# A change to a kernel

A Trainium2 kernel in raw Bass. Each change is traced through the code before it is run; then its result is given, and at the end why.

## The inputs

From the reference program:

~~~python
D_MODEL = 1024
BATCH = 1
SEQ = 512
DEPTH = 2
DEC_BATCH = 1
DEC_SEQ = 32
PAST_LEN = 1024
CHUNK = 64
N_A_LAYERS = DEPTH // 2
N_B_LAYERS = DEPTH - N_A_LAYERS
POOL_WINDOWS = (2, 4, 8, 16)
N_POOL_GROUPS = len(POOL_WINDOWS)
POOL_GROUP_DIM = D_MODEL // N_POOL_GROUPS
POOL_BUF = max(POOL_WINDOWS) - 1
N_HEADS = 16
HEAD_DIM = D_MODEL // N_HEADS
KV_WIDTH = N_HEADS * HEAD_DIM
ATTN_SCALE = HEAD_DIM ** -0.5
QBLOCK = 128
FORGET_BIAS = 2.0
N_EXPERTS = 16
N_EXPERT_GROUPS = 4
EXPERTS_PER_GROUP = N_EXPERTS // N_EXPERT_GROUPS
TOP_K = 2
D_EXPERT = D_MODEL // 2
EPS = 1e-6
NEG_INF = -1e30
kernel_name = 'yoco_pool_fox_moe_stream_step'
_drawn_inputs = setup_inputs
def setup_inputs(seed: int = 0) -> dict:
    key = jax.random.key(seed)
    ks = jax.random.split(key, 32)
    def nrm(k, shape, s):
        return s * jax.random.normal(k, shape, jnp.float32)
    return {
        'x_prompt': nrm(ks[0], (BATCH, SEQ, D_MODEL), 1.0),
        'x_sample': nrm(ks[1], (DEC_BATCH, DEC_SEQ, D_MODEL), 1.0),
        'cache_pool': nrm(ks[2], (N_A_LAYERS, DEC_BATCH, POOL_BUF, D_MODEL), 1.0),
        'cache_k': nrm(ks[3], (DEC_BATCH, PAST_LEN, N_HEADS, HEAD_DIM), 1.0),
        'cache_v': nrm(ks[4], (DEC_BATCH, PAST_LEN, N_HEADS, HEAD_DIM), 1.0),
        'cache_logf': jax.nn.log_sigmoid(FORGET_BIAS + nrm(ks[5], (DEC_BATCH, PAST_LEN, N_HEADS), 0.5)),
        'c_prompt': nrm(ks[6], (BATCH, D_MODEL), 1.0),
        'c_sample': nrm(ks[7], (DEC_BATCH, D_MODEL), 1.0),
        'ada_w': nrm(ks[8], (DEPTH, D_MODEL, 6 * D_MODEL), 0.5 * D_MODEL ** -0.5),
        'ada_b': nrm(ks[9], (DEPTH, 6 * D_MODEL), 0.02),
        'norm_g': 1.0 + nrm(ks[10], (DEPTH, 2, D_MODEL), 0.02),
        'w_pool': nrm(ks[11], (N_A_LAYERS, N_POOL_GROUPS, POOL_GROUP_DIM, POOL_GROUP_DIM), POOL_GROUP_DIM ** -0.5),
        'pool_scale': 1.0 + nrm(ks[12], (N_A_LAYERS, D_MODEL), 0.1),
        'kv_ada_w': nrm(ks[13], (D_MODEL, 2 * D_MODEL), 0.5 * D_MODEL ** -0.5),
        'kv_ada_b': nrm(ks[14], (2 * D_MODEL,), 0.02),
        'kv_norm': 1.0 + nrm(ks[15], (D_MODEL,), 0.02),
        'w_kvf': nrm(ks[16], (D_MODEL, 2 * KV_WIDTH + N_HEADS), D_MODEL ** -0.5),
        'b_f': FORGET_BIAS + nrm(ks[17], (N_HEADS,), 0.5),
        'k_norm': 1.0 + nrm(ks[18], (HEAD_DIM,), 0.02),
        'w_q': nrm(ks[19], (N_B_LAYERS, D_MODEL, KV_WIDTH), D_MODEL ** -0.5),
        'q_norm': 1.0 + nrm(ks[20], (N_B_LAYERS, HEAD_DIM), 0.02),
        'w_o': nrm(ks[21], (N_B_LAYERS, KV_WIDTH, D_MODEL), KV_WIDTH ** -0.5),
        'w_router': nrm(ks[22], (D_MODEL, N_EXPERTS), D_MODEL ** -0.5),
        'b_router': nrm(ks[23], (N_EXPERTS,), 0.01),
        'w_gate': nrm(ks[24], (DEPTH, N_EXPERTS, D_MODEL, D_EXPERT), D_MODEL ** -0.5),
        'w_up': nrm(ks[25], (DEPTH, N_EXPERTS, D_MODEL, D_EXPERT), D_MODEL ** -0.5),
        'w_down': nrm(ks[26], (DEPTH, N_EXPERTS, D_EXPERT, D_MODEL), D_EXPERT ** -0.5),
    }
def setup_inputs(seed=0):
    import zlib
    import numpy as np
    out = dict(_drawn_inputs(seed))
    spreads = {}
    factors = {'cache_logf': 8.0, 'k_norm': 2.834, 'q_norm': 8.0}
    for name, (base, spread) in spreads.items():
        noise = np.random.default_rng([zlib.crc32(name.encode()), seed]).standard_normal(out[name].shape)
        drawn = base * np.exp(spread * noise) if base else spread * noise
        out[name] = jnp.asarray(drawn.astype(out[name].dtype))
    for name, factor in factors.items():
        out[name] = (out[name] * factor).astype(out[name].dtype)
    return out
~~~

## The kernel

This version passes the check below. Parts that the changes do not touch are left out, as marked.

~~~python
import concourse.bass as bass
from concourse import mybir
from contextlib import ExitStack
def bass_yoco_stream_step(
    nc, x_prompt, x_sample, cache_pool, cache_k, cache_v, cache_logf, c_prompt, c_sample,
    ada_w, ada_b, norm_g, w_pool, pool_scale, kv_ada_w, kv_ada_b, kv_norm, w_kvf, b_f,
    k_norm, w_q, q_norm, w_o, w_router, b_router, w_gate, w_up, w_down,
    y_prompt, y_sample, pool_prompt, k_prompt, v_prompt, logf_prompt,
    pool_sample, k_sample, v_sample, logf_sample,
):
    fp32, bf16, i32 = mybir.dt.float32, mybir.dt.bfloat16, mybir.dt.int32
    ALU, ACT, AX = mybir.AluOpType, mybir.ActivationFunctionType, mybir.AxisListType
    P = 128
    D = x_prompt.shape[2]
    SEQ, DEC = x_prompt.shape[1], x_sample.shape[1]
    PAST = cache_k.shape[1]
    NH, HD = cache_k.shape[2], cache_k.shape[3]
    NE = w_router.shape[1]
# ... lines 19 to 24 left out
    EPS, NEG = 1e-6, -1e30
    KC = D // P
    KE = DE // P
    TP = SEQ // P
    TS = TP
    NT = TP + 1
    TOK = SEQ + DEC
    NPAIR = NH // 2
    CT = PAST // P
    NF = TP + CT + 1
    SCALE = HD ** -0.5
    rows = [P] * TP + [DEC]
    col = [t * P for t in range(NT)]
    NASSIGN = 2 * TOK
    NOV = NASSIGN // P
    XROWS = NASSIGN + P
    YROWS = NE * P + NOV * P
    ada_d = nc.dram_tensor("ada_d", (2, 14 * D), fp32, kind="Internal").ap()
    xs_d = nc.dram_tensor("xs_d", (XROWS, D), fp32, kind="Internal").ap()
    ys_d = nc.dram_tensor("ys_d", (YROWS, D), fp32, kind="Internal").ap()
    f_d = nc.dram_tensor("f_d", (NF * NH, P), fp32, kind="Internal").ap()
# ... lines 46 to 54 left out
    proj_src = ([kvf_v[:, :, 512 * c:512 * (c + 1)] for c in range(4)]
# ... lines 56 to 60 left out
    G_SLOT, U_SLOT, D_SLOT = 0, 2, 4
    NPE = NE // 2
# ... lines 63 to 69 stand in the diff
        def sb(name, shape, dt=fp32):
            return ctx.enter_context(nc.sbuf_tensor(name, shape, dt))
        def sem(name):
            return ctx.enter_context(nc.semaphore(name))
        x = sb("x", [P, NT, D])
        h = sb("h", [P, NT, D])
        hT_raw = sb("hT_raw", [P, KC * TOK])
        ring = sb("ring", [P, 6, 4096])
        mod = sb("mod", [P, 3, 2, D])
        gainb = sb("gainb", [P, D])
        hT = hT_raw[:, :].rearrange("p (k t) -> p k t", k=KC)
        partT = hT_raw[:, 0:TOK]
# ... lines 82 to 85 left out
        hf = h[:, :, :].rearrange("p t d -> p (t d)")
# ... lines 87 to 92 left out
        rf = ring[:, :, :].rearrange("p s n -> p (s n)")
        kk = rf[:, 8192:8192 + NT * D].rearrange("p (t d) -> p t d", t=NT)
# ... lines 95 to 115 stand in the diff
        smask = sb("smask", [P, DEC])
# ... lines 117 to 124 left out
        cs = sb("cs", [P, 2, KC])
# ... lines 126 to 128 left out
        eps = sb("eps", [P, 1])
# ... lines 130 to 132 left out
        knb = sb("knb", [P, HD])
        qnb = sb("qnb", [P, HD])
# ... lines 135 to 174 left out
        ss = bandf[:, 1024:1024 + NT * NH].rearrange("p (t n) -> p t n", t=NT)
# ... lines 176 to 179 left out
        pb = [ctx.enter_context(nc.psum_tensor(f"pb{i}", [P, 512], fp32)) for i in range(8)]
# ... lines 181 to 185 left out
        slot_loaded = [sem(f"slot{i}_loaded") for i in range(6)]
        unit_used = sem("unit_used")
# ... lines 188 to 193 stand in the diff
        bias_loaded = [sem(f"adab{i}_loaded") for i in range(2)]
        ada_staged = sem("ada_staged")
        ada_stored = [sem(f"ada{i}_stored") for i in range(7)]
        ab_loaded = sem("ab_loaded")
        a_ready = sem("a_ready")
        g_loaded = sem("g_loaded")
# ... lines 200 to 206 stand in the diff
        root_ready = sem("root_ready")
# ... lines 208 to 214 left out
        tr_act = sem("tr_act")
        tr_dve = sem("tr_dve")
        logits_done = sem("logits_done")
# ... lines 218 to 232 left out
        proj_done = sem("proj_done")
        proj_act = sem("proj_act")
        proj_dve = sem("proj_dve")
        f_done = sem("f_done")
        part_done = sem("part_done")
        part_copied = sem("part_copied")
# ... lines 239 to 249 left out
        nfb_loaded = sem("nfb_loaded")
        kv_out = sem("kv_out")
        qk_ss = sem("qk_ss")
        qk_root = sem("qk_root")
        qk_ready = sem("qk_ready")
# ... lines 255 to 304 left out
        def bc(ap, n, axis):
            a = ap.unsqueeze(axis)
            shape = list(a.shape)
            shape[axis] = n
            return a.to_broadcast(shape)
        block = ctx.enter_context(nc.Block())
        STAGES = [(0, 1, norm_g[0, 0]), (3, 4, norm_g[0, 1]), (6, 7, kv_norm), (8, 9, norm_g[1, 0]),
# ... lines 312 to 317 left out
        def _(sp):
            def load(slot, src):
                dst = ring[:, slot, :]
                if len(src.shape) == 3:
                    dst = dst.rearrange("p (k n) -> p k n", k=src.shape[1])
                sp.dma_start(dst, src).then_inc(slot_loaded[slot], 16)
# ... lines 324 to 336 left out
            def experts(layer):
# ... lines 338 to 341 left out
                def first(kind, e):
                    view, slot = {"g": (wg_v, G_SLOT + e), "u": (wu_v, U_SLOT + e), "d": (wd_v, D_SLOT + e)}[kind]
# ... lines 344 to 350 stand in the diff
                    load(slot, w(view, e))
                def turn(e, par):
                    sp.wait_ge(E.gate, e + (e0 - 1))
                    load(G_SLOT + par, w(wg_v, e))
                    sp.wait_ge(E.down, 2 * e + (2 * e0 - 4))
# ... lines 356 to 362 stand in the diff
                    first(kind, int(e))
# ... lines 364 to 392 left out
            sp.wait_ge(proj_dve, 2 * NT)
            sp.dma_start(v_prompt[0].rearrange("(t p) h d -> p t (h d)", p=P), vv[:, 0:TP, :]).then_inc(kv_out, 16)
            sp.dma_start(v_sample[0].rearrange("p h d -> p (h d)"), vv[0:DEC, TS, :]).then_inc(kv_out, 16)
            sp.wait_ge(lf_ready, 1)
            sp.dma_start(logf_prompt[0].rearrange("(t p) h -> p t h", p=P), LF[:, 0:TP, :]).then_inc(kv_out, 16)
            sp.dma_start(logf_sample[0], LF[0:DEC, NF - 1, :]).then_inc(kv_out, 16)
            sp.wait_ge(qk_ready, NT)
            sp.dma_start(k_prompt[0].rearrange("(t p) h d -> p t (h d)", p=P), kk[:, 0:TP, :]).then_inc(kv_out, 16)
# ... lines 401 to 407 stand in the diff
                dst = y_prompt[0, t * P:(t + 1) * P, :] if t < TP else y_sample[0]
                sp.dma_start(dst, x[0:rows[t], t, :]).then_inc(out_stored, 16)
            sp.wait_ge(kv_out, 16 * 6)
# ... lines 411 to 413 left out
        def _(pool):
            g = nc.gpsimd
            count = [0]
            def link(ins):
                count[0] += 1
                ins.then_inc(chain_p, 1)
                pool.wait_ge(chain_p, count[0])
# ... lines 421 to 458 left out
            def load_ab(m):
                shift, scale, gain = STAGES[m]
# ... lines 461 to 472 left out
            def load_g(i):
# ... lines 474 to 477 left out
                g.dma_start(mod[:, 2, 0, :], ada_d[0:1, v * D:(v + 1) * D].to_broadcast([P, D])).then_inc(g_loaded, 16)
                g.dma_start(mod[0:DEC, 2, 1, :], ada_d[1:2, v * D:(v + 1) * D].to_broadcast([DEC, D])).then_inc(g_loaded, 16)
            load_ab(0)
            load_g(0)
            pool.wait_ge(a_ready, 1)
# ... lines 483 to 495 stand in the diff
                            out=xs_d[:, :], out_offset=bass.IndirectOffsetOnAxis(ap=posi[0:rows[t], 0, r, t:t + 1], axis=0),
                            in_=h[0:rows[t], t, :], in_offset=None).then_inc(scattered, 16)
# ... lines 498 to 507 left out
                def step(e, par, more):
# ... lines 509 to 514 left out
                    dst = ys_d[row:row + P, :] if isinstance(e, int) else ys_d[bass.ds(row, P), :]
                    g.dma_start(dst, ysb[:, par, :]).then_inc(y_stored[par], 16)
# ... lines 517 to 527 stand in the diff
                        g.dma_start(xg[:, 0, :], xs_d[bass.ds(off, P), :]).then_inc(ov_x[layer], 16)
                        pool.wait_ge(ov_act[layer], 4 * j + 4)
                        pool.wait_ge(ov_dve[layer], 3 * j + 3)
                        g.dma_start(ys_d[bass.ds(j * P + NE * P, P), :], ysb[:, 0, :]).then_inc(ov_y[layer], 16)
                        pool.wait_ge(ov_y[layer], 16 * j + 16)
                for t in range(NT):
                    for r in range(2):
                        g.indirect_dma_start(
                            out=yg[0:rows[t], t, r, :], out_offset=None, in_=ys_d[:, :],
                            in_offset=bass.IndirectOffsetOnAxis(ap=posi[0:rows[t], 1, r, t:t + 1], axis=0),
                        ).then_inc(yg_loaded[t], 16)
# ... lines 539 to 549 stand in the diff
            for gi in range(4):
                if gi == 1:
                    pool.wait_ge(at_o, TP * NH)
# ... lines 553 to 556 left out
                g.dma_start(cv[b], cvv[gi]).then_inc(sa_loaded[b], 16)
                for j in range(4):
                    src = fv[gi, j, TP:NF, :].unsqueeze(0)
# ... lines 560 to 567 left out
        def _(pe):
            T = nc.tensor
            def ada(grp, units=range(4)):
                bank = pb[grp % 2]
                if grp >= 2 and units[0] == 0:
                    pe.wait_ge(ada_staged, grp - 1)
                for u in units:
                    n = 4 * grp + u
                    pe.wait_ge(slot_loaded[ada_slot[n]], 16 * (n // 6 + 1))
                    w = ring[:, ada_slot[n], :].rearrange("p (k j n) -> p k j n", k=2, j=4)
                    for k in range(2):
                        for j in range(4):
                            last = T.matmul(bank[32 * j:32 * j + 32, :], cT[:, 2 * u + k, :], w[:, k, j, :],
                                            start=(u == 0 and k == 0), stop=(u == 3 and k == 1),
                                            tile_position=(0, 32 * j))
                    last.then_inc(unit_used, 1)
            def transposes(src, idx, srcready, half_cols, tiles=range(NT)):
                for t in tiles:
                    srcready(t)
                    for b in range(2):
                        s = idx * NT + t
                        if s:
                            pe.wait_ge((tr_act, tr_dve)[b], s)
                        for c in range(4):
                            last = T.transpose(pb[2 + b][:, c * P:c * P + rows[t]], half_cols(src, t, 4 * b + c),
                                               ident[0:rows[t], 0:rows[t]])
                        last.then_inc(tr_done, 1)
            def by_stride(src, t, k):
                return src[0:rows[t], t, k:D:KC]
            def by_chunk(src, t, k):
# ... lines 598 to 604 stand in the diff
                            k = j * KC // 4 + i
                            last = T.matmul(bank[32 * j:32 * j + 32, 0:n], wrf[:, k, :, :].rearrange("p a e -> p (a e)"),
                                            hT[:, k, c0:c0 + n], start=(i == 0), stop=(i == KC // 4 - 1),
                                            tile_position=(0, 32 * j))
# ... lines 609 to 615 stand in the diff
                for t in range(NT) if layer == 0 else range(TP - 1, NT):
                    h_transposed(6 * layer, 4 * layer or 1, t)
# ... lines 618 to 624 stand in the diff
                T.matmul(pb[6][:, 128:128 + NT * NE], tri_s[:, :], m, start=True, stop=True)
                T.matmul(pb[7][:, 128:128 + NT * NE], ones[:, :], m, start=True, stop=True).then_inc(rank_done, 1)
            def pe_tx(S, i, b, par):
                for half, done in enumerate((S.xt_act, S.xt_dve)):
                    if not (isinstance(i, int) and i + b == 0):
                        pe.wait_ge(done, i + b)
# ... lines 631 to 751 left out
            for t in range(NT):
# ... lines 753 to 755 left out
                for b in range(2):
# ... lines 757 to 763 left out
                                            start=(k == 0), stop=(k == 1))
# ... lines 765 to 816 stand in the diff
            with pe.Fori(0, NPAIR) as j:
# ... lines 818 to 831 left out
                def turn(n):
# ... lines 833 to 858 left out
            with pe.Fori(0, 2) as gp:
                for par in range(2):
# ... lines 861 to 880 left out
                    T.transpose(pb[2][0:DEC, 0:P], Ss[:, PAST:SK], ident[:, :]).then_inc(sa_t, 1)
# ... lines 882 to 887 left out
            transposes(oo, 5, lambda t: None, by_stride)
# ... lines 889 to 902 stand in the diff
            route(1)
            ranks(1)
            experts(1)
        @block.scalar
        def _(act):
# ... lines 908 to 917 left out
            def load_bias(grp):
                src = (ada_b[0], grp * 2048) if grp < 3 else (kv_ada_b, 0) if grp == 3 else (ada_b[1], (grp - 4) * 2048)
                if grp >= 2:
                    act.wait_ge(ada_staged, grp - 1)
                for s in range(2):
                    A.dma_start(adab[s:P:32, grp % 2, :],
                                src[0][src[1]:src[1] + 2048].rearrange("(j n) -> j n", j=4)).then_inc(bias_loaded[grp % 2], 16)
            def store_ada(grp):
                act.wait_ge(ada_staged, grp + 1)
                for s in range(2):
                    A.dma_start(ada_d[s, grp * 2048:(grp + 1) * 2048].rearrange("(j n) -> j n", j=4),
                                stage[s:P:32, grp % 2, :]).then_inc(ada_stored[grp], 16)
# ... lines 930 to 940 left out
            def copy_transposed(idx, dst, tiles=range(NT)):
                for t in tiles:
                    act.wait_ge(tr_done, 2 * (idx * NT + t) + 1)
                    A.activation(dst[:, 0:4, col[t]:col[t] + rows[t]],
                                 pb[2][:, :].rearrange("p (c t) -> p c t", c=4)[:, :, 0:rows[t]],
                                 ACT.Copy).then_inc(tr_act, 1)
# ... lines 947 to 963 left out
            for t in range(NT):
                for b in range(2):
# ... lines 966 to 968 left out
                    A.activation(diffT[:, 4 * b:4 * b + 4, 0:rows[t]],
                                 pb[2 + b][:, :].rearrange("p (c t) -> p c t", c=4)[:, :, 0:rows[t]],
                                 ACT.Copy).then_inc(mix_diffT, 1)
                if t:
                    root_of_mixed(t - 1)
# ... lines 974 to 988 stand in the diff
                e0 = layer * NE
                def copy_x(S, i, b, par, with_wait=True):
# ... lines 991 to 993 left out
                    A.activation(xgT[:, par, 0:4, :], pb[0][:, :].rearrange("p (c t) -> p c t", c=4),
                                 ACT.Copy).then_inc(S.xt_act, 1)
# ... lines 996 to 1036 left out
                for t in range(NT):
                    act.wait_ge(yg_loaded[t], 32 * (layer + 1))
                    A.activation(yg[0:rows[t], t, 0, :], yg[0:rows[t], t, 0, :], ACT.Copy,
                                 scale=wts[0:rows[t], 0, t:t + 1]).then_inc(yg_scaled, 1)
                    if layer == 0:
                        if t >= 2:
                            copy_transposed(1, hT, [t - 2])
                        if t:
# ... lines 1045 to 1050 stand in the diff
            act.wait_ge(combined, NT)
            square_root(3, TS)
            copy_transposed(1, hT, [TP - 1])
            def copy_proj(c, dst):
                u, t = divmod(c, NT)
                act.wait_ge(proj_done, c + 1)
                if t < TP:
                    last = A.activation(dst[u // 2][:, t, 512 * (u % 2):512 * (u % 2) + 512], pb[4 + c % 2][:, :], ACT.Copy)
                else:
                    for j in range(4):
# ... lines 1061 to 1103 stand in the diff
                    A.activation(nfh[:, s, :], nfb[:, bass.ds(2 * j + s, 1), :, :].rearrange("p o t k -> p (o t k)"),
                                 ACT.Copy).then_inc(at_nf, 1)
# ... lines 1106 to 1110 left out
                def out(n):
# ... lines 1112 to 1114 left out
                    A.activation(oo[:, b, bass.ds(j * 2 * HD + s * HD, HD)], pb[6 + n % 2][:, 0:HD], ACT.Copy,
                                 scale=rs[:, n, 1:2]).then_inc(at_o, 1)
# ... lines 1117 to 1151 left out
        def _(dve):
            V = nc.vector
            n_chain = [0]
            def link(ins):
                n_chain[0] += 1
                ins.then_inc(chain_v, 1)
                dve.wait_ge(chain_v, n_chain[0])
# ... lines 1159 to 1165 left out
            def stage_ada(grp):
                if grp >= 2:
                    dve.wait_ge(ada_stored[grp - 2], 32)
                dve.wait_ge(bias_loaded[grp % 2], 32 * (grp // 2 + 1))
                dve.wait_ge(unit_used, 4 * (grp + 1))
                V.tensor_tensor(stage[:, grp % 2, :], pb[grp % 2][:, :], adab[:, grp % 2, :], ALU.add).then_inc(ada_staged, 1)
# ... lines 1172 to 1190 left out
            def norm_tile(m, n_root, t):
                r, s = rows[t], t // TP
                if n_root:
                    dve.wait_ge(root_ready, NT * (n_root - 1) + t + 1)
                    link(V.reciprocal(rstd[0:r, t:t + 1], rstd[0:r, t:t + 1]))
                V.scalar_tensor_tensor(out=h[0:r, t, :], in0=x[0:r, t, :], scalar=rstd[0:r, t:t + 1],
                                       in1=mod[0:r, 0, s, :], op0=ALU.mult, op1=ALU.mult).then_inc(norm_mul, 1)
                dve.wait_ge(norm_mul, NT * m + t + 1)
                V.tensor_tensor(h[0:r, t, :], h[0:r, t, :], mod[0:r, 1, s, :], ALU.add).then_inc(h_ready, 1)
            def copy_transposed(idx, dst, tiles=range(NT)):
                for t in tiles:
                    dve.wait_ge(tr_done, 2 * (idx * NT + t) + 2)
                    V.tensor_copy(dst[:, 4:8, col[t]:col[t] + rows[t]],
                                  pb[3][:, :].rearrange("p (c t) -> p c t", c=4)[:, :, 0:rows[t]]).then_inc(tr_dve, 1)
# ... lines 1205 to 1227 left out
            V.memset(t5[:, 1, :], 0.0).then_inc(g_free, 1)
# ... lines 1229 to 1235 stand in the diff
                link(V.tensor_reduce(out, a, axis=AX.X, op=op))
# ... lines 1237 to 1333 left out
            def experts(layer):
# ... lines 1335 to 1379 left out
                for t in range(NT):
# ... lines 1381 to 1387 left out
                    if layer == 0 and t >= 2:
                        copy_transposed(1, hT, [t - 2])
# ... lines 1390 to 1397 stand in the diff
            V.memset(t5[:, 1, :], 0.0).then_inc(g_free, 1)
            norm_tile(2, 3, TS)
            copy_transposed(1, hT, [TP - 1])
            def copy_proj(c):
                u, t = divmod(c, NT)
                dve.wait_ge(proj_done, c + 1)
                dst = (kk, vv, qq)[u // 2]
                if t < TP:
                    last = V.tensor_copy(dst[:, t, 512 * (u % 2):512 * (u % 2) + 512], pb[4 + c % 2][:, :])
                else:
                    for j in range(4):
# ... lines 1409 to 1434 stand in the diff
            V.tensor_tensor(z[:, 0:TP, :], zp[:, 0:TP, :], bc(bfb[:, :], TP, 1), ALU.add)
            link(V.tensor_tensor(z[0:DEC, TS, :], zp[0:DEC, TS, :], bfb[0:DEC, :], ALU.add))
            V.scalar_tensor_tensor(out=za[:, :, :], in0=z[:, :, :], scalar=-1.0, in1=z[:, :, :],
                                   op0=ALU.mult, op1=ALU.max).then_inc(f_abs, 1)
# ... lines 1439 to 1442 left out
            V.scalar_tensor_tensor(out=LF[0:DEC, NF - 1, :], in0=z[0:DEC, TS, :], scalar=0.0, in1=za[0:DEC, TS, :],
# ... lines 1444 to 1459 stand in the diff
                tt(tF[:, t, :], tF[:, t, :], tF[:, t - 1, :], ALU.add)
# ... lines 1461 to 1463 left out
            link(V.tensor_copy(Fs[:, 0, :], c6[:, 0, :]))
# ... lines 1465 to 1473 stand in the diff
            dve.wait_ge(tr_act, NT * 5)
# ... lines 1475 to 1579 left out
def kernel(**inputs):
# ... lines 1581 to 1591 left out
    B, S, D = shape['x_prompt']
    BD, SD, _ = shape['x_sample']
    LA, _, PB, _ = shape['cache_pool']
    H, HD = shape['cache_k'][2:]
# ... lines 1596 to 1602 left out
~~~

## The check

Each version is built for the chip and then run in the instruction-level simulator with its race detector on. The run must end, and the outputs must be finite and agree with the reference within bounds. A version can fail by a data race, a semaphore race, a deadlock, NaN or inf, wrong values, a read of memory that it has not written, or a refusal by the build. The simulator fills memory that was never written with NaN and refuses most reads of bytes that still belong to an earlier tile.

## Change 1, to the kernel above

~~~diff
--- before.py
+++ after.py
@@ -63,7 +63,7 @@
     ada_slot = [n % 6 for n in range(NADA)]
     before0 = [ada_slot.count(s) for s in range(6)]
     before_proj = [n + NPE for n in before0]
-    before1 = [n + (3, 3, 1, 1, 0, 0)[s] for s, n in enumerate(before_proj)]
+    before1 = [n + (4, 4, 0, 0, 0, 0)[s] for s, n in enumerate(before_proj)]
     MOE_BEFORE = [before0, before1]
     ctx = ExitStack()
     with ctx:
@@ -95,21 +95,22 @@
         qq = rf[:, 13312:13312 + NT * D].rearrange("p (t d) -> p t d", t=NT)
         vv = rf[:, 18432:18432 + NT * D].rearrange("p (t d) -> p t d", t=NT)
         yg = rf[:, 8192:8192 + NT * 2 * D].rearrange("p (t r n) -> p t r n", t=NT, r=2)
-        kT = hT
-        qT = hf[:, 0:KC * TOK].rearrange("p (k t) -> p k t", k=KC)
-        nfb = rf[:, 8192:8192 + NH * SEQ].rearrange("p (h t k) -> p h t k", h=NH, t=TP)
-        oo = rf[:, 0:NT * D].rearrange("p (t d) -> p t d", t=NT)
-        qz = rf[:, 5120:5120 + 2 * SEQ].rearrange("p (s t) -> p s t", s=2)
-        S_sb = rf[:, 6144:8192].rearrange("p (b n) -> p b n", b=4)
+        kT = hf[:, 0:KC * TOK].rearrange("p (k t) -> p k t", k=KC)
+        qT = hT
+        nfb = rf[:, 0:NH * SEQ].rearrange("p (h t k) -> p h t k", h=NH, t=TP)
+        oo = rf[:, 8192:8192 + NT * D].rearrange("p (t d) -> p t d", t=NT)
+        qz = rf[:, 13312:13312 + 2 * SEQ].rearrange("p (s t) -> p s t", s=2)
+        S_sb = rf[:, 14336:16384].rearrange("p (b n) -> p b n", b=4)
+        partT_f = rf[:, 13312:13312 + TOK]
         mf = mod[:, :, :, :].rearrange("p a s d -> p (a s d)")
         PT = rf[:, 23552:24576].rearrange("p (b n) -> p b n", b=2)
         ck = [v.rearrange("p (t n) -> p t n", t=CT) for v in (mf[:, 0:2048], rf[:, 16384:18432])]
-        cv = [v.rearrange("p (t n) -> p t n", t=CT) for v in (mf[:, 2048:4096], hf[:, 0:2048])]
-        bias_s = [mf[:, 4096:4096 + (CT + 1) * P], hf[:, 2048:2048 + (CT + 1) * P]]
-        kTc = [rf[:, 23552:24576], rf[:, 5120:6144]]
+        cv = [v.rearrange("p (t n) -> p t n", t=CT) for v in (mf[:, 2048:4096], hT_raw[:, 0:2048])]
+        bias_s = [mf[:, 4096:4096 + (CT + 1) * P], hT_raw[:, 2048:2048 + (CT + 1) * P]]
+        kTc = [rf[:, 23552:24576], rf[:, 13312:14336]]
         SK = PAST + DEC
-        Ss = rf[:, 6144:6144 + SK]
-        PTs = hf[:, 3200:3200 + (CT + 1) * P].rearrange("p (t n) -> p t n", t=CT + 1)
+        Ss = rf[:, 14336:14336 + SK]
+        PTs = hT_raw[:, 3200:3200 + (CT + 1) * P].rearrange("p (t n) -> p t n", t=CT + 1)
         ident = sb("ident", [P, P])
         identb = sb("identb", [P, P], bf16)
         causal = sb("causal", [P, P], bf16)
@@ -188,6 +189,7 @@
         x_loaded = sem("x_loaded")
         small_loaded = sem("small_loaded")
         tail_stored = sem("tail_stored")
+        rows_filled = sem("rows_filled")
         c_loaded = sem("c_loaded")
         c_silu = sem("c_silu")
         c_ready = sem("c_ready")
@@ -200,7 +202,6 @@
         gp_ready = sem("gp_ready")
         adab_zero = sem("adab_zero")
         qk_sq = sem("qk_sq")
-        qk_ms = sem("qk_ms")
         at_nf = sem("at_nf")
         g_free = sem("g_free")
         squares = sem("squares")
@@ -344,7 +345,7 @@
                     if layer == 0:
                         last = max(n for n in range(NADA) if ada_slot[n] == slot)
                         sp.wait_ge(unit_used, last + 1)
-                    elif kind == "u":
+                    elif kind == "g":
                         sp.wait_ge(o_done, 2 * NT)
                     else:
                         sp.wait_ge(tr_done, 2 * NT * 6)
@@ -356,7 +357,7 @@
                     load(D_SLOT + 1 - par, w(wd_v, e - 1))
                     sp.wait_ge(E.up, e + (e0 - 1))
                     load(U_SLOT + par, w(wu_v, e))
-                order = ["g0", "u0", "g1", "d0", "u1"] if layer == 0 else ["g0", "d0", "g1", "u0", "u1"]
+                order = ["g0", "u0", "g1", "d0", "u1"] if layer == 0 else ["u0", "d0", "u1", "g0", "g1"]
                 for n, (kind, e) in enumerate(order):
                     if layer == 0 and n == 2:
                         sp.wait_ge(xg_loaded[1], 16)
@@ -401,7 +402,7 @@
             sp.dma_start(k_sample[0].rearrange("p h d -> p (h d)"), kk[0:DEC, TS, :]).then_inc(kv_out, 16)
             sp.wait_ge(at_o, TP * NH)
             for n in range(6, 8):
-                load(2 + n % 2, proj_src[n])
+                load(n % 2, proj_src[n])
             experts(1)
             for t in range(NT):
                 sp.wait_ge(combined, NT + t + 1)
@@ -483,13 +484,10 @@
             g.dma_start(gainb[:, :], pool_scale[0:1, :].to_broadcast([P, D])).then_inc(g_loaded, 16)
             load_ab(1)
             g.dma_start(xs_d[NASSIGN:XROWS, :], x_prompt[0, 0:P, :]).then_inc(tail_stored, 16)
-            for j in range(0, NOV, TP):
-                n = min(TP, NOV - j) * P
-                g.dma_start(ys_d[(NE + j) * P:(NE + j) * P + n, :], x_prompt[0, 0:n, :]).then_inc(tail_stored, 16)
             load_g(1)
             def dispatch(layer):
                 pool.wait_ge(pos_ready, layer + 1)
-                pool.wait_ge(tail_stored, 16 * (1 + (NOV + TP - 1) // TP))
+                pool.wait_ge(tail_stored, 16)
                 for t in range(NT):
                     for r in range(2):
                         g.indirect_dma_start(
@@ -517,11 +515,16 @@
                 with pool.Fori(0, NE // 2 - 1) as i:
                     for par in range(2):
                         step(2 * i + par, par, True)
+                if layer == 0:
+                    for j in range(0, NOV, TP):
+                        n = min(TP, NOV - j) * P
+                        g.dma_start(ys_d[(NE + j) * P:(NE + j) * P + n, :], x_prompt[0, 0:n, :]).then_inc(rows_filled, 16)
                 step(NE - 2, 0, False)
                 step(NE - 1, 1, False)
                 n_ov = pool.value_load(tabi[0:1, NE + 2 * NOV:NE + 2 * NOV + 1], min_val=0, max_val=NOV)
                 for par in range(2):
                     pool.wait_ge(y_stored[par], 16 * (NE // 2) * (layer + 1))
+                pool.wait_ge(rows_filled, 16 * ((NOV + TP - 1) // TP))
                 with pool.If(n_ov > 0):
                     with pool.Fori(0, n_ov) as j:
                         off = pool.value_load(tabi[0:1, bass.ds(NE + NOV + j, 1)], min_val=0, max_val=NASSIGN)
@@ -539,11 +542,13 @@
             dispatch(0)
             load_ab(3)
             pool.wait_ge(f_stored, 32)
+            for half in range(2):
+                pool.wait_ge(proj_done, NT * (5 + half))
+                for t in range(TP):
+                    h0, n = half * NH // 2, NH // 2
+                    src = f_d[t * NH + h0:t * NH + h0 + n, :].unsqueeze(0).to_broadcast([P, n, P])
+                    g.dma_start(nfb[:, h0:h0 + n, t, :], src).then_inc(nfb_loaded, 16)
             pool.wait_ge(tr_done, 2 * NT * 5)
-            pool.wait_ge(kv_out, 16 * 6)
-            for t in range(TP):
-                src = f_d[t * NH:(t + 1) * NH, :].unsqueeze(0).to_broadcast([P, NH, P])
-                g.dma_start(nfb[:, :, t, :], src).then_inc(nfb_loaded, 16)
             ckv = cache_k[0].rearrange("(t p) (g h) d -> g p t (h d)", p=P, g=4)
             cvv = cache_v[0].rearrange("(t p) (g h) d -> g p t (h d)", p=P, g=4)
             fv = f_d.rearrange("(i g j) k -> g j i k", g=4, j=4)
@@ -598,7 +603,7 @@
                 return src[0:rows[t], t, k * P:(k + 1) * P]
             def h_transposed(idx, stage_no, t):
                 transposes(h, idx, lambda t: pe.wait_ge(h_ready, NORM_DONE[stage_no] - NT + t + 1), by_stride, [t])
-            def narrow_product(turn, banks, which, done):
+            def narrow_product(turn, banks, which, part, done):
                 for bank, c0, n in ((pb[banks[0]], 0, SEQ), (pb[banks[1]], SEQ, DEC)):
                     for i in range(KC // 4):
                         for j in range(4):
@@ -609,7 +614,7 @@
                 last.then_inc(part_done, 1)
                 pe.wait_ge(part_copied, 2 * turn)
                 for t in range(NT):
-                    last = T.matmul(pb[6][0:rows[t], t * NE:(t + 1) * NE], partT[:, col[t]:col[t] + rows[t]],
+                    last = T.matmul(pb[6][0:rows[t], t * NE:(t + 1) * NE], part[:, col[t]:col[t] + rows[t]],
                                     sel[:, which, :], start=True, stop=True)
                 last.then_inc(done, 1)
             def route(layer):
@@ -618,7 +623,7 @@
                 s = 6 * layer * NT
                 pe.wait_ge(tr_act, s + NT)
                 pe.wait_ge(tr_dve, s + NT)
-                narrow_product((1, 3)[layer], (4, 5), 0, logits_done)
+                narrow_product((1, 3)[layer], (4, 5), 0, partT, logits_done)
             def ranks(layer):
                 pe.wait_ge(pick_ready, layer + 1)
                 m = Mb[:, :, :].rearrange("p t e -> p (t e)")
@@ -765,52 +770,66 @@
                     last.then_inc(mix_y, 1)
                 if t < 4:
                     ada(3, [t])
-            ada(4)
             route(0)
+            ada(4, [0, 1])
+            ranks(0)
+            ada(4, [2, 3])
             ada(5)
-            ranks(0)
             ada(6)
             pe.wait_ge(ada_staged, 7)
             experts(0)
-            def project(u0, n_units, ready_pass, stage_no, fpart):
-                h_transposed(ready_pass, stage_no, 0)
-                c = u0 * NT
-                for u in range(u0, u0 + n_units):
+            def project(c):
+                u, t = divmod(c, NT)
+                w = ring[:, u % 2, :]
+                if t == 0:
                     pe.wait_ge(slot_loaded[u % 2], 16 * (before_proj[u % 2] + u // 2 + 1))
-                    w = ring[:, u % 2, :]
-                    for t in range(NT):
-                        if u == u0:
-                            if t + 1 < NT:
-                                h_transposed(ready_pass, stage_no, t + 1)
-                            pe.wait_ge(tr_act, ready_pass * NT + t + 1)
-                            pe.wait_ge(tr_dve, ready_pass * NT + t + 1)
-                        if c >= 2:
-                            pe.wait_ge((proj_act, proj_dve)[c % 2], c // 2)
-                        for k in range(KC):
-                            if t < TP:
-                                last = T.matmul(pb[4 + c % 2][:, :], hT[:, k, col[t]:col[t] + P],
-                                                w[:, k * 512:(k + 1) * 512], start=(k == 0), stop=(k == KC - 1))
-                                continue
-                            for j in range(4):
-                                last = T.matmul(pb[4 + c % 2][32 * j:32 * j + DEC, 0:P], hT[:, k, SEQ:TOK],
-                                                w[:, k * 512 + j * P:k * 512 + (j + 1) * P],
-                                                start=(k == 0), stop=(k == KC - 1), tile_position=(0, 32 * j))
-                        last.then_inc(proj_done, 1)
-                        c += 1
-                if fpart:
-                    narrow_product(2, (0, 1), 1, f_done)
-            project(0, 4, 1, 2, True)
-            project(4, 2, 2, 3, False)
+                if u in (0, 4):
+                    turn = (1 if u == 0 else 2) * NT + t + 1
+                    pe.wait_ge(tr_act, turn)
+                    pe.wait_ge(tr_dve, turn)
+                if c >= 2:
+                    pe.wait_ge((proj_act, proj_dve)[c % 2], c // 2)
+                for k in range(KC):
+                    if t < TP:
+                        last = T.matmul(pb[4 + c % 2][:, :], hT[:, k, col[t]:col[t] + P],
+                                        w[:, k * 512:(k + 1) * 512], start=(k == 0), stop=(k == KC - 1))
+                        continue
+                    for j in range(4):
+                        last = T.matmul(pb[4 + c % 2][32 * j:32 * j + DEC, 0:P], hT[:, k, SEQ:TOK],
+                                        w[:, k * 512 + j * P:k * 512 + (j + 1) * P],
+                                        start=(k == 0), stop=(k == KC - 1), tile_position=(0, 32 * j))
+                last.then_inc(proj_done, 1)
+            h_transposed(1, 2, 0)
+            for t in range(NT):
+                if t + 1 < NT:
+                    h_transposed(1, 2, t + 1)
+                project(t)
+            narrow_product(2, (0, 1), 1, partT_f, f_done)
+            for c in range(NT, 2 * NT):
+                project(c)
             pe.wait_ge(lf_ready, 1)
             lf = LF[:, :, :].rearrange("p t n -> p (t n)")
             T.matmul(pb[6][:, 0:NF * NH], tri_i[:, :], lf, start=True, stop=True)
             T.matmul(pb[7][:, 0:NF * NH], ones[:, :], lf, start=True, stop=True).then_inc(csum_done, 1)
+            for c in range(2 * NT, 3 * NT):
+                project(c)
             pe.wait_ge(F_ready, 1)
             ff = Fs[:, :, :].rearrange("p t n -> p (t n)")
             T.transpose(pb[0][:, 0:P], ff[:, 0:P], ident[:, :])
             T.transpose(pb[0][0:NF * NH - P, P:2 * P], ff[:, P:NF * NH], ident[:, :]).then_inc(fT_done, 1)
-            transposes(kk, 3, lambda t: pe.wait_ge(qk_ready, t + 1), by_chunk)
-            transposes(qq, 4, lambda t: pe.wait_ge(qk_ready, NT + t + 1), by_chunk)
+            for t in range(NT):
+                project(3 * NT + t)
+                if t:
+                    h_transposed(2, 3, t - 1)
+            h_transposed(2, 3, TS)
+            for t in range(NT):
+                project(4 * NT + t)
+                transposes(kk, 3, lambda t: pe.wait_ge(qk_ready, t + 1), by_chunk, [t])
+            for t in range(NT):
+                project(5 * NT + t)
+                if t:
+                    transposes(qq, 4, lambda t: pe.wait_ge(qk_ready, NT + t + 1), by_chunk, [t - 1])
+            transposes(qq, 4, lambda t: pe.wait_ge(qk_ready, NT + t + 1), by_chunk, [TS])
             pe.wait_ge(tr_act, 5 * NT)
             pe.wait_ge(tr_dve, 5 * NT)
             NB = 2 * TP
@@ -889,14 +908,14 @@
             pe.wait_ge(tr_act, 6 * NT)
             pe.wait_ge(tr_dve, 6 * NT)
             for u in range(2):
-                pe.wait_ge(slot_loaded[2 + u], 16 * (before_proj[2 + u] + 1))
+                pe.wait_ge(slot_loaded[u], 16 * (before_proj[u] + 4))
             for c in range(2 * NT):
                 t, u = divmod(c, 2)
                 if c >= 2:
                     pe.wait_ge(o_added, c - 1)
                 for k in range(KC):
                     last = T.matmul(pb[4 + u][0:rows[t], :], hT[:, k, col[t]:col[t] + rows[t]],
-                                    ring[:, 2 + u, k * 512:(k + 1) * 512], start=(k == 0), stop=(k == KC - 1))
+                                    ring[:, u, k * 512:(k + 1) * 512], start=(k == 0), stop=(k == KC - 1))
                 last.then_inc(o_done, 1)
                 if u and t >= 2:
                     h_transposed(6, 4, t - 2)
@@ -974,15 +993,13 @@
             root_of_mixed(TS)
             store_ada(3)
             load_bias(5)
-            store_ada(4)
-            load_bias(6)
-            def copy_partials(turn, banks):
+            def copy_partials(turn, banks, part):
                 act.wait_ge(part_done, turn)
-                A.activation(partT[:, 0:SEQ], pb[banks[0]][:, :], ACT.Copy).then_inc(part_copied, 1)
-                A.activation(partT[:, SEQ:TOK], pb[banks[1]][:, 0:DEC], ACT.Copy).then_inc(part_copied, 1)
+                A.activation(part[:, 0:SEQ], pb[banks[0]][:, :], ACT.Copy).then_inc(part_copied, 1)
+                A.activation(part[:, SEQ:TOK], pb[banks[1]][:, 0:DEC], ACT.Copy).then_inc(part_copied, 1)
             def route(layer):
                 copy_transposed(6 * layer, hT, (range(NT), range(TP - 1, NT))[layer])
-                copy_partials((1, 3)[layer], (4, 5))
+                copy_partials((1, 3)[layer], (4, 5), partT)
                 act.wait_ge(l_ready, layer + 1)
                 A.activation(sc[:, :, :], L[:, :, :], ACT.Exp).then_inc(exp_ready, 1)
             def experts(layer):
@@ -1045,6 +1062,8 @@
                             act.wait_ge(combined, t)
                             square_root(3, t - 1)
             route(0)
+            store_ada(4)
+            load_bias(6)
             store_ada(5)
             store_ada(6)
             experts(0)
@@ -1061,43 +1080,74 @@
                         c0 = 512 * (u % 2) + j * P
                         last = A.activation(dst[u // 2][0:DEC, t, c0:c0 + P], pb[4 + c % 2][32 * j:32 * j + DEC, 0:P], ACT.Copy)
                 last.then_inc(proj_act, 1)
-            def squares_of(src, n0):
-                for t in range(NT):
-                    if n0 + t >= 2:
-                        act.wait_ge(qk_ss, n0 + t - 1)
-                    A.activation(mod[0:rows[t], 2, (n0 + t) % 2, :], src[0:rows[t], t, :], ACT.Square).then_inc(qk_sq, 1)
-            def root(n):
-                act.wait_ge(qk_ms, n)
-                A.activation(ss[:, :, :], ss[:, :, :], ACT.Sqrt).then_inc(qk_root, 1)
-            for c in range(0, 4 * NT, 2):
-                copy_proj(c, (kk, vv, qq))
-                if c == 0:
-                    copy_transposed(1, hT, [TS])
-            copy_partials(2, (0, 1))
+            def head_root(src, n, t, last):
+                r = rows[t]
+                act.wait_ge(proj_act, last // 2 + 1)
+                act.wait_ge(proj_dve, (last + 1) // 2)
+                if n >= 2:
+                    act.wait_ge(qk_ss, n - 1)
+                A.activation(mod[0:r, 2, n % 2, :], src[0:r, t, :], ACT.Square).then_inc(qk_sq, 1)
+                act.wait_ge(qk_ss, n + 1)
+                A.activation(ss[0:r, t, :], ss[0:r, t, :], ACT.Sqrt, scale=1.0 / HD, bias=eps[0:r, :]).then_inc(qk_root, 1)
+            def k_root(t):
+                head_root(kk, t, t, NT + t)
+            def q_root(t):
+                head_root(qq, NT + t, t, 5 * NT + t)
+            def proj(*cs):
+                for c in cs:
+                    copy_proj(c, (kk, vv, qq))
+            def th(*tiles):
+                copy_transposed(2, hT, tiles)
+            def tk(*tiles):
+                copy_transposed(3, kT, tiles)
+            def tq(*tiles):
+                copy_transposed(4, qT, tiles)
+            proj(0)
+            copy_transposed(1, hT, [TS])
+            proj(2, 4)
+            copy_partials(2, (0, 1), partT_f)
             act.wait_ge(f_abs, 1)
             A.activation(za[:, :, :], za[:, :, :], ACT.Exp, scale=-1.0).then_inc(f_exp, 1)
             act.wait_ge(f_1p, 1)
             A.activation(za[:, :, :], za[:, :, :], ACT.Ln).then_inc(f_ln, 1)
-            copy_transposed(2, hT, range(TP))
-            copy_proj(4 * NT, (kk, vv, qq))
-            copy_transposed(2, hT, [TS])
-            act.wait_ge(proj_dve, 2 * NT)
-            squares_of(kk, 0)
-            root(1)
-            for c in range(4 * NT + 2, 6 * NT, 2):
-                copy_proj(c, (kk, vv, qq))
-            act.wait_ge(proj_dve, 3 * NT)
+            proj(6, 8)
+            k_root(0)
+            proj(10)
+            k_root(1)
+            proj(12)
+            k_root(2)
+            proj(14)
+            k_root(3)
             act.wait_ge(fT_done, 1)
             A.activation(fT[:, 0, :], pb[0][:, 0:P], ACT.Copy, scale=-1.0).then_inc(fT_ready, 1)
             A.activation(fT[0:NF * NH - P, 1, :], pb[0][0:NF * NH - P, P:2 * P], ACT.Copy, scale=-1.0).then_inc(fT_ready, 1)
             act.wait_ge(fT_ready, 2)
             A.dma_start(f_d[0:P, :], fT[:, 0, :]).then_inc(f_stored, 16)
             A.dma_start(f_d[P:NF * NH, :], fT[0:NF * NH - P, 1, :]).then_inc(f_stored, 16)
-            squares_of(qq, NT)
-            root(2)
-            copy_transposed(3, kT)
-            copy_transposed(4, qT)
-            act.wait_ge(nfb_loaded, 16 * TP)
+            k_root(4)
+            proj(16)
+            th(0, 1)
+            proj(18)
+            th(2, 3, 4)
+            proj(20)
+            tk(0, 1)
+            proj(22)
+            tk(2, 3)
+            proj(24)
+            tk(4)
+            q_root(0)
+            proj(26)
+            tq(0)
+            q_root(1)
+            tq(1)
+            q_root(2)
+            proj(28)
+            tq(2)
+            q_root(3)
+            q_root(4)
+            tq(3, 4)
+            act.wait_ge(kv_out, 16 * 6)
+            act.wait_ge(nfb_loaded, 2 * 16 * TP)
             NB = 2 * TP
             with act.Fori(0, NPAIR) as j:
                 for s in range(2):
@@ -1229,7 +1279,6 @@
             stage_ada(3)
             for t in range(TP - 1, NT):
                 norm_tile(1, 2, t)
-            stage_ada(4)
             def tt(out, a, b, op):
                 link(V.tensor_tensor(out, a, b, op))
             def red(out, a, op=ALU.max):
@@ -1390,8 +1439,9 @@
                     if layer == 0 and t:
                         norm_tile(2, 3, t - 1)
             pick(0)
+            places(0)
+            stage_ada(4)
             stage_ada(5)
-            places(0)
             stage_ada(6)
             experts(0)
             link(V.memset(t5[:, 0, :], 0.0))
@@ -1409,26 +1459,32 @@
                         c0 = 512 * (u % 2) + j * P
                         last = V.tensor_copy(dst[0:DEC, t, c0:c0 + P], pb[4 + c % 2][32 * j:32 * j + DEC, 0:P])
                 last.then_inc(proj_dve, 1)
-            def head_norm(src, gain, n0):
-                for t in range(NT):
-                    r = rows[t]
-                    dve.wait_ge(qk_sq, n0 + t + 1)
-                    V.tensor_reduce(ss[0:r, t, :], mod[0:r, 2, (n0 + t) % 2, :].rearrange("p (h d) -> p h d", h=NH),
-                                    axis=AX.X, op=ALU.add).then_inc(qk_ss, 1)
-                dve.wait_ge(qk_ss, n0 + NT)
-                V.tensor_scalar(ss[:, :, :], ss[:, :, :], 1.0 / HD, EPS, ALU.mult, ALU.add).then_inc(qk_ms, 1)
-                dve.wait_ge(qk_root, n0 // NT + 1)
-                link(V.reciprocal(ss[:, :, :], ss[:, :, :]))
-                for t in range(NT):
-                    r = rows[t]
-                    v = src[0:r, t, :].rearrange("p (h d) -> p h d", h=NH)
-                    link(V.tensor_tensor(v, v, bc(ss[0:r, t, :], HD, 2), ALU.mult))
-                    V.tensor_tensor(v, v, bc(gain[0:r, :], NH, 1), ALU.mult).then_inc(qk_ready, 1)
-            for c in range(1, 4 * NT, 2):
-                copy_proj(c)
-                if c == 1:
-                    copy_transposed(1, hT, [TS])
-            link(V.memset(ss[:, :, :], float(HD)))
+            def head_norm(src, gain, n, t):
+                r = rows[t]
+                dve.wait_ge(qk_sq, n + 1)
+                V.tensor_reduce(ss[0:r, t, :], mod[0:r, 2, n % 2, :].rearrange("p (h d) -> p h d", h=NH),
+                                axis=AX.X, op=ALU.add).then_inc(qk_ss, 1)
+                dve.wait_ge(qk_root, n + 1)
+                link(V.reciprocal(ss[0:r, t, :], ss[0:r, t, :]))
+                v = src[0:r, t, :].rearrange("p (h d) -> p h d", h=NH)
+                link(V.tensor_tensor(v, v, bc(ss[0:r, t, :], HD, 2), ALU.mult))
+                V.tensor_tensor(v, v, bc(gain[0:r, :], NH, 1), ALU.mult).then_inc(qk_ready, 1)
+            def proj(*cs):
+                for c in cs:
+                    copy_proj(c)
+            def k_heads(t):
+                head_norm(kk, knb, t, t)
+            def q_heads(t):
+                head_norm(qq, qnb, NT + t, t)
+            def th(*tiles):
+                copy_transposed(2, hT, tiles)
+            def tk(*tiles):
+                copy_transposed(3, kT, tiles)
+            def tq(*tiles):
+                copy_transposed(4, qT, tiles)
+            proj(1)
+            copy_transposed(1, hT, [TS])
+            proj(3)
             link(V.memset(z[:, :, :], 0.0))
             dve.wait_ge(f_done, 1)
             zp = pb[6][:, 0:NT * NH].rearrange("p (t e) -> p t e", t=NT)
@@ -1444,16 +1500,15 @@
                                    op0=ALU.min, op1=ALU.subtract)
             V.scalar_tensor_tensor(out=LF[:, 0:TP, :], in0=z[:, 0:TP, :], scalar=0.0, in1=za[:, 0:TP, :],
                                    op0=ALU.min, op1=ALU.subtract).then_inc(lf_ready, 1)
+            proj(5)
             scale_ready(3)
-            for t in range(NT):
-                norm_tile(3, 0, t)
-                if t:
-                    copy_transposed(2, hT, [t - 1])
-            copy_proj(4 * NT + 1)
-            copy_transposed(2, hT, [TS])
-            head_norm(kk, knb, 0)
-            for c in range(4 * NT + 3, 6 * NT, 2):
-                copy_proj(c)
+            norm_tile(3, 0, 0)
+            proj(7)
+            norm_tile(3, 0, 1)
+            norm_tile(3, 0, 2)
+            proj(9)
+            norm_tile(3, 0, 3)
+            norm_tile(3, 0, 4)
             dve.wait_ge(csum_done, 1)
             link(V.tensor_copy(tF[:, :, :], pb[7][:, 0:NF * NH].rearrange("p (t n) -> p t n", t=NF)))
             for t in range(1, TP - 1):
@@ -1465,9 +1520,36 @@
             link(V.tensor_copy(Fs[:, TP, :], c6[:, TP, :]))
             tt(Fs[:, 1:TP, :], c6[:, 1:TP, :], tF[:, 0:TP - 1, :], ALU.add)
             V.tensor_tensor(Fs[:, TP + 1:NF, :], c6[:, TP + 1:NF, :], tF[:, TP:NF - 1, :], ALU.add).then_inc(F_ready, 1)
-            head_norm(qq, qnb, NT)
-            copy_transposed(3, kT)
-            copy_transposed(4, qT)
+            k_heads(0)
+            k_heads(1)
+            proj(11)
+            k_heads(2)
+            proj(13)
+            k_heads(3)
+            k_heads(4)
+            proj(15)
+            th(0)
+            proj(17)
+            th(1, 2)
+            proj(19)
+            th(3, 4)
+            tk(0)
+            proj(21)
+            tk(1, 2)
+            proj(23)
+            tk(3, 4)
+            proj(25)
+            q_heads(0)
+            tq(0)
+            q_heads(1)
+            proj(27)
+            tq(1)
+            q_heads(2)
+            tq(2)
+            q_heads(3)
+            proj(29)
+            q_heads(4)
+            tq(3, 4)
             dve.wait_ge(ada_stored[6], 32)
             link(V.memset(qz, 0.0))
             link(V.memset(qbd[:, :, :, :], 0.0))
~~~

### Trace

1. Hunks in order.
- `before1`: six-slot load counts.
- Views: `kT`/`qT` swap between `hT_raw` and `hf`. `nfb` goes to slots 0-1, `oo`, `qz`, `S_sb`, `Ss`, `kTc[1]` to slots 2-3, sample buffers to `hT_raw`. `partT_f` is new.
- Semaphores: `rows_filled` in, `qk_ms` out.
- SP: waits and order of layer 1 loads, and `w_o` in slots 0-1.
- Pool: the `ys_d` fill moves later, and `nfb` loads go by halves.
- PE: `ada(4)` split, `project(c)` interleaved with transposes, `w_o` slots.
- ACT and DVE: stores, staging, per-tile head norms and new orders.

2. Slot counts. With TOK = 544 and NT = 5, `proj_src[0..5]` alternate over slots 0 and 1, three each. `load(n % 2, proj_src[n])` for n = 6, 7 adds one each, giving 4, 4, 0, 0, 0, 0. PE waits `16 * (before_proj[u] + 4)`, which is that total. Product u reads `ring[:, u, ...]`. The counts agree.

3. Do the layer 1 loads overwrite live bytes? `oo` is 8192..13311, `qz` and `kTc[1]` 13312..14335, and `Ss` ends at 15391, all in slots 2-3. `u0` and `u1` go to slots 2 and 3 after `tr_done >= 60`, when the last `oo` transposes are complete. PE issued them behind all sample work. `d0` goes to slot 4 under the same wait. `g0` and `g1` replace `w_o` after `o_done >= 10`, its last product. Closed.

4. `nfb` half 0 covers heads 0-7, floats 0..4095, slot 0. It waits `proj_done >= 25`; unit 4 (c = 20..24) is slot 0's last reader. Half 1 is slot 1 and waits 30, unit 5's end. Eight DMAs give 128, and ACT waits `2 * 16 * TP` = 128. `w_o` comes after `at_o`, which follows ACT's reads of `nfb`. Closed.

5. `oo` now lies on `kk`, whose normalized values go out by DMA. ACT has gained `act.wait_ge(kv_out, 16 * 6)` before the attention loop, replacing the removed pool wait. There are six stores, two each for v, logf and k. Prompt outputs are ACT writes, behind it. The sample write of `oo` is in left-out lines.

6. `partT_f` is 13312..13855, under old `yg` and future `qq` tile 0. ACT writes it after `combined >= NT`, so `yg` is dead. PE reads it in `narrow_product` before issuing c = 20, the first product copied into `qq`. The write precedes the read by `part_copied >= 4`. Its banks 0 and 1 are reused by the `fT` transposes after that wait. Closed.

7. Can `kT` in `hf` destroy norm output? `tk(0)` needs the transpose of `kk` tile 0, issued after `h_transposed(2, 3, TS)`, so every read of `h` is complete. DVE's `norm_tile(3, 0, 0)` follows `proj(5)`, and product 5 lies behind all pass 1 transposes.
Can `qT` in `hT` destroy query input? Transpose of `qq` tile t-1 is issued after `project(25 + t)`; products 20 + t-1 and 25 + t-1 already read that column block, and later products read only higher columns. `th(t-1)` is likewise behind `project(15 + t)`. Sample views end at 3200 + 1152 = 4352, the size of `hT_raw`, and odd `gi` loads wait for `at_o`.

8. Root waits. `k_root(0)`: last = 5, so `proj_act >= 3` (c = 0, 2, 4) and `proj_dve >= 3` (1, 3, 5). `k_root(4)`: last = 9, 5 and 5. `q_root(2)`: last = 27, 14 and 14; `q_root(4)`: 29, 15 and 15. The square buffer alternates and waits `qk_ss >= n - 1`, so reduction n-2 has ended. DVE waits `qk_sq`, ACT waits `qk_ss >= n + 1`, DVE waits `qk_root >= n + 1`, then reciprocal and first multiply are linked. The Trainium skill's VectorE page warns that a same-engine read after write can be stale without a semaphore; `link` supplies it. `ss` needs no memset, since only `0:r` is read. The formula remains sqrt(sum/HD + eps).

9. Deadlock in the first part. PE reaches c = 4 with act 2 (c = 0, 2). Narrow product needs ACT's partial copies, after `proj(4)`, product issued. c = 5 needs dve 2 (1, 3). c = 7 needs `proj(5)`, after the logistic chain, whose ACT half precedes `proj(6)`. c = 9 needs `proj(7)`, c = 11 `proj(9)`. c = 12 needs ACT `proj(10)` behind `k_root(0)`, which needs DVE `k_heads(0)` behind `csum_done`; PE issued that sum before c = 10. c = 13 needs `proj(11)` behind `k_heads(1)`, whose root follows ACT `proj(10)`. c = 15 needs `k_heads(2)`, root after `proj(12)`. c = 17 needs `k_heads(4)`, whose root follows the `fT` copy; those transposes precede c = 15. No cycle.

10. Middle and last trips. Pass 2 tile 1 needs tr 11: ACT `th(0)` after `proj(16)`, DVE `th(0)` after `proj(15)`, both ready. Tile 4 needs 14: DVE `th(3)` after `proj(19)`, issued. `kk` tile 2 needs 17: DVE `tk(1)` after `proj(21)`. `qq` tile 0 needs tr 20 and `q_heads(0)` after `proj(25)`. `qq` tile 2, after c = 28, needs `q_root(2)` (`proj(27)`) and `tq(1)` on both. `qq` tile 3 needs `proj(28)`, `tq(2)`, then `q_heads(3)`. `qq` tile 4 needs `q_heads(4)` after DVE `proj(29)`, and `tq(3)` behind that root on ACT; tile 3's transpose is already issued. All end at 25.

11. Ada reorder. `ranks(0)` uses banks 6 and 7 between the halves of bank 0's group, and no group is broken. DVE `pick`, `places` need only `route(0)` and `ranks(0)`. `ada(6)` waits staged 5, protecting bank 0. ACT `store_ada(4)`, `load_bias(6)` wait staged 5, which DVE reaches with `load_bias(4)` and units to 20. `stage_ada(6)` gets `ada_stored[4]` and the bias, both issued before ACT waits staged 6. No cycle.

12. `ys_d` fill: NOV = 8, two DMAs, rows 2048..3071, end exactly at YROWS. `rows_filled >= 32` precedes both overflow writes and gathers. In layer 1 the total already stands. Expert rows stay below 2048, disjoint. `dispatch` needs only the `xs_d` tail, 16.

13. `ss` shares `bandf` with left-out views; `k_heads(0)` now runs right after `F_ready`, while PE may read `Fs`. The printed lines do not place `Fs` there. This is the remaining uncertainty. The riskiest new access is the `qT` write into `hT` during unit 5, closed by issuing each `qq` transpose after the products that read its column block. The forecast is a pass.

Verdict before the run: it passes the check (chance of passing: 84 in 100).

### Result

The version passed the check.

## Why change 1 passed

A near version failed with a data race:

~~~text
RaceCondition: Single-core race (core 0)
READ(ring) without proper synchronization with prior op WRITE(ring) which is Activation instruction #215, but this READ is only synchronized with Activation instructions through #214.
Prior Instruction I-4126 : ACT Activation wait:S[proj_done]>=27 out=[dt.float32@ring_set+14848:[[24576, 128], [1, 512]]] in=[dt.float32@pb4_set:[[512, 128], [1, 512]], 0, 1, 0] func=ActivationFunctionType.Copy  update:S[proj_act]++1
Current Instruction I-4131 : ACT Activation wait:S[qk_ss]>=5 out=[dt.float32@mod_set+4096:[[6144, 128], [1, 1024]]] in=[dt.float32@ring_set+14336:[[24576, 128], [1, 1024]], 0, 1, 0] func=ActivationFunctionType.Square  update:S[qk_sq]++1
~~~

From that version to this one (the hunks that bear on the fault; 3 others are left out):

~~~diff
--- before.py
+++ after.py
@@ -1081,7 +1081,8 @@
                         last = A.activation(dst[u // 2][0:DEC, t, c0:c0 + P], pb[4 + c % 2][32 * j:32 * j + DEC, 0:P], ACT.Copy)
                 last.then_inc(proj_act, 1)
-            def head_root(src, n, t, others):
+            def head_root(src, n, t, last):
                 r = rows[t]
-                act.wait_ge(proj_dve, others)
+                act.wait_ge(proj_act, last // 2 + 1)
+                act.wait_ge(proj_dve, (last + 1) // 2)
                 if n >= 2:
                     act.wait_ge(qk_ss, n - 1)
@@ -1090,7 +1091,7 @@
                 A.activation(ss[0:r, t, :], ss[0:r, t, :], ACT.Sqrt, scale=1.0 / HD, bias=eps[0:r, :]).then_inc(qk_root, 1)
             def k_root(t):
-                head_root(kk, t, t, NT)
+                head_root(kk, t, t, NT + t)
             def q_root(t):
-                head_root(qq, NT + t, t, (5 * NT + t + 1) // 2)
+                head_root(qq, NT + t, t, 5 * NT + t)
             def proj(*cs):
                 for c in cs:
~~~

The easiest place to break was the new per-tile `head_root`. Its `ACT.Square` reads a tile whose halves come from two engines, one of them ACT itself.

For those copies the near version waited only on `proj_dve`. The message names the pair. I-4126 waits `proj_done` >= 27, so it is the ACT copy of c = 26, writing ring 14848, the second half of `qq` tile 1. I-4131 is the Square of `q_root(1)`, reading 1024 floats from 14336. It waits `qk_ss` >= 5, which is n - 1 for n = 6. ACT order alone did not count: the read was "only synchronized with Activation instructions through #214", and the write is #215.

This version adds `act.wait_ge(proj_act, last // 2 + 1)`. For last = 26 that is 14, exactly the even copies 0 to 26. `(last + 1) // 2` is 13, the odd copies 1 to 25.

The deciding rule is the message's: for an ACT read, an earlier ACT write of the same bytes must be ordered before it by a wait or an explicit drain. The Trainium skill's VectorE page agrees that same-engine read-after-write needs a semaphore, and measured a ScalarE accumulator case. The near version on a chip is not run.

The trace in hindsight. The forecast was right. Step 8 decided it: it counted both waits of `head_root`. It named the stale-read rule only for DVE's `link`, without saying that `proj_act` covers ACT's own copy, and it did not work q tile 1.

Step 6 is false in "Its banks 0 and 1 are reused by the `fT` transposes": both printed transposes write `pb[0]` only. Its closing wait still holds.

The other recounted numbers stand: 4352 floats, 128 for `nfb_loaded`, 32 for `rows_filled`, `tr_act` and `tr_dve` ending at 25.

Step 5 left the sample write of `oo` to left-out lines, and step 13 left the place of `Fs` open. The pass settles both for the simulator's check only.

To carry over. When a reduction over whole tiles becomes per-tile work interleaved with the copies that fill those tiles, check that the reader waits for every writer's last increment, including increments from its own engine.
